# A change to a kernel

A Trainium2 kernel in raw Bass. Each change is traced through the code before it is run; then its result is given, and at the end why.

## The inputs

From the reference program:

~~~python
D_MODEL = 2048
BATCH = 1
SEQ = 256
DEPTH = 2
CHUNK = 64
N_MEM = 256
HEAD_DIM = 64
A_HEADS = 16
A_LEFT_CHUNKS = 8
A_BAND = (A_LEFT_CHUNKS + 1) * CHUNK
REL_CLIP = 128
B_HEADS = 16
B_KV_HEADS = 2
B_GROUP = B_HEADS // B_KV_HEADS
B_WINDOW = 128
B_LEFT_CHUNKS = B_WINDOW // CHUNK - 1
ROPE_THETA = 10000.0
A_W = A_HEADS * HEAD_DIM
B_QW = B_HEADS * HEAD_DIM
B_KW = B_KV_HEADS * HEAD_DIM
ATT_IN = 3 * A_W + B_QW + 2 * B_KW
ATT_OUT = A_W + B_QW
D_RNN = D_MODEL
RNN_BLOCKS = 16
RNN_BLOCK_W = D_RNN // RNN_BLOCKS
RNN_CONV = 4
LRU_C = 8.0
XA_HEADS = 4
XA_HEAD_DIM = 128
XA_W = XA_HEADS * XA_HEAD_DIM
D_FF = 5632
FFN_CONV = 3
EPS = 1e-6
N_ATT = (DEPTH + 1) // 2
N_REC = DEPTH // 2
kernel_name = "hybrid_chunked_relpos_swa_sink_rglru_convffn"
~~~

The reference program's inputs, by name, type and shape:

~~~text
x: float32 [1, 256, 2048]
mem: float32 [1, 256, 2048]
att_norm: float32 [1, 2048]
att_w_in: float32 [1, 2048, 4352]
att_a_qnorm: float32 [1, 64]
att_a_knorm: float32 [1, 64]
att_a_relbias: float32 [1, 16, 257]
att_b_qnorm: float32 [1, 64]
att_b_knorm: float32 [1, 64]
att_b_sinks: float32 [1, 16]
att_w_out: float32 [1, 2048, 2048]
rec_norm: float32 [1, 2048]
rec_w_in: float32 [1, 2048, 4096]
rec_conv_w: float32 [1, 4, 2048]
rec_conv_b: float32 [1, 2048]
rec_gate_a_w: float32 [1, 16, 128, 128]
rec_gate_a_b: float32 [1, 2048]
rec_gate_x_w: float32 [1, 16, 128, 128]
rec_gate_x_b: float32 [1, 2048]
rec_lambda: float32 [1, 2048]
rec_w_out: float32 [1, 2048, 2048]
mem_norm: float32 [2048]
xa_norm: float32 [2, 2048]
xa_wq: float32 [2, 2048, 512]
xa_wkv: float32 [2, 2048, 1024]
xa_qnorm: float32 [2, 128]
xa_knorm: float32 [2, 128]
xa_wo: float32 [2, 512, 2048]
ffn_norm: float32 [2, 2048]
ffn_w_up: float32 [2, 2048, 11264]
ffn_conv_w: float32 [2, 3, 11264]
ffn_conv_b: float32 [2, 11264]
ffn_w_down: float32 [2, 5632, 2048]
~~~

## The kernel

This version passes the check below. Parts that the changes do not touch are left out, as marked.

~~~python
import concourse.bass as bass
from concourse import mybir
from contextlib import ExitStack
import numpy as np
P = 128
D_MODEL, SEQ, N_MEM = 2048, 256, 256
KT = D_MODEL // P
TT = SEQ // P
CHUNK, HEAD_DIM = 64, 64
A_HEADS, B_HEADS, B_KV_HEADS, REL_CLIP = 16, 16, 2, 128
XA_HEADS, XA_DIM = 4, 128
XA_W = XA_HEADS * XA_DIM
A_W = A_HEADS * HEAD_DIM
D_FF = 5632
FT = D_FF // P
# ... lines 16 to 18 left out
SLOTS = 4
UE = 1024
COLS = 512
NEG = -1e30
SQ = 32
TOK_DOWN = FT // 2
X_TURNS = {8: (0, 0), 9: (0, 1), 10: (1, 0), 11: (1, 1)}
U_FULL = KT // 2
# ... lines 27 to 41 left out
HALO, RUN = 4, 4 + CHUNK
UP_ITER = FT // 4
MOVES = 16 * 16
FIRST_UNITS = [(b, u) for u in range(U_FULL - 2) for b in range(2)] + [(b, u) for b in range(2) for u in (U_FULL - 2, U_FULL - 1)]
FIRST_SQUARES = {1: (0,), 2: (1,), 3: (2, 3), 4: (4,), 5: (5, 6), 6: (7,)}
FIRST_ADDS = {5: ((0, 2, 2),), 7: ((4, 6, 2),), 8: ((0, 4, 2),), 9: ((0, 1, 1),)}
# ... lines 48 to 53 stand in the diff
        self.sem, self.n, self.i, self.per, self.at = sem, 0, None, 0, 0
    def mark(self, ins):
        ins.then_inc(self.sem, 1)
        self.n += 1
        return self.n
    def need(self, eng, n):
        eng.wait_ge(self.sem, n if self.i is None else n + self.i * self.per)
    def link(self, eng, ins):
        self.need(eng, self.mark(ins))
    def enter(self, i, per):
        self.i, self.per, self.at = i, per, self.n
# ... lines 65 to 67 left out
def trunk(nc, t):
    F, R = mybir.dt.float32, mybir.dt.float32r
    ALU, ACT, X = mybir.AluOpType, mybir.ActivationFunctionType, mybir.AxisListType.X
    ctx = ExitStack()
    with ctx:
        top = [(nc.sbuf_base + 63) // 64 * 64]
        def at(name, offset, shape, dt=F):
            return nc.alloc_sbuf_tensor_at(name, [P] + shape, dt, offset=offset)
        def size(shape):
            n = 4
            for s in shape:
                n *= s
            return (n + 31) // 32 * 32
# ... lines 81 to 84 left out
        def sem(name):
            return ctx.enter_context(nc.semaphore(name))
        XT = top[0]
        xT = sb("xT", [KT, SEQ])
        XG = top[0]
        xg_hl = sb("xg_hl", [KT, 2, SEQ], R)
        xg_hi, xg_lo = xg_hl[:, :, 0, :], xg_hl[:, :, 1, :]
        raw = sb("raw", [SLOTS, UE])
        w_hi = sb("w_hi", [SLOTS, UE], R)
        w_lo = sb("w_lo", [SLOTS, UE], R)
        AR = top[0]
        a_hl = sb("a_hl", [FT, 2, SEQ], R)
        a_hi, a_lo = a_hl[:, :, 0, :], a_hl[:, :, 1, :]
        y_iter = at("y_iter", AR, [UP_ITER, 4, 2, SEQ])
        y_hl = y_iter[:, :, :, :, :].rearrange("p i k h n -> p (i k) h n")
        R1 = AR + size([KT, 2, SEQ])
        R2 = R1 + size([FT - KT, SEQ])
        FFN = top[0]
        UT, ZT = FFN, FFN + size([4, 4, RUN])
        u_t = sb("u_t", [4, 4, RUN])
        z_t = sb("z_t", [4, 4, RUN])
        y_up = at("y_up", UT, [TT, COLS])
        u_dn = at("u_dn", UT, [TT, 4, 4, SQ])
        z_dn = at("z_dn", ZT, [4, TT, 4, SQ])
        kmem = [at("kmem0", FFN, [XA_HEADS, N_MEM]), sb("kmem1", [XA_HEADS, N_MEM])]
        vmem = [at("vmem0", FFN + 4096, [TT, XA_W]), sb("vmem1", [TT, XA_W])]
# ... lines 111 to 116 stand in the diff
        ones = sb("ones", [P])
        gains = sb("gains", [7, KT])
        fconv = sb("fconv", [FT * 2 * 4])
        rconst = sb("rconst", [KT, 8])
# ... lines 121 to 126 left out
        assert top[0] <= nc.sbuf_usable_end, (top[0], nc.sbuf_usable_end)
        memT = at("memT", FFN, [KT, N_MEM])
# ... lines 129 to 170 left out
        sqrt_t = at("sqrt_t", R1 + 20544, [4, SEQ])
        a_rec = at("a_rec", R2, [4, SEQ])
        u_rec = at("u_rec", R2 + 4096, [4, SEQ])
        g_rec = at("g_rec", R2 + 8192, [4, SEQ])
# ... lines 175 to 180 stand in the diff
        hi_done, lo_done, pe_unit = sem("hi_done"), sem("lo_done"), sem("pe_unit")
        gains_in, table_in, bias_in = sem("gains_in"), sem("table_in"), sem("bias_in")
        half_in, hi_half, ident_in = sem("half_in"), sem("hi_half"), sem("ident_in")
        mem_in = [sem(f"mem_in{j}") for j in range(4)]
# ... lines 185 to 198 left out
        proj_free = sem("proj_free")
# ... lines 200 to 202 left out
        up_out, zt_ready, ut_in, halo_done = sem("up_out"), sem("zt_ready"), sem("ut_in"), sem("halo_done")
        tap_done, mid_done, conv_done, gelu_done = sem("tap_done"), sem("mid_done"), sem("conv_done"), sem("gelu_done")
        g_ready, g_hi, g_lo = sem("g_ready"), sem("g_hi"), sem("g_lo")
# ... lines 206 to 208 left out
        a_ready, sqrt_ready, ix_ready, m_ready = sem("a_ready"), sem("sqrt_ready"), sem("ix_ready"), sem("m_ready")
        u_ready, h_ready, gp_ready = sem("u_ready"), sem("h_ready"), sem("gp_ready")
        ry_ready, ry_hi, ry_lo = sem("ry_ready"), sem("ry_hi"), sem("ry_lo")
        sp_exp, sp_done = sem("sp_exp"), sem("sp_done")
# ... lines 213 to 218 stand in the diff
        for name, n in (("tok", N_TOK), ("mem", N_MEMP), ("out0", N_OUT), ("xq0", N_XQ), ("xo0", N_XO), ("up0", N_UP), ("down0", N_DOWN),
                        ("rec", N_REC), ("out1", N_OUT), ("xq1", N_XQ), ("xo1", N_XO), ("up1", N_UP), ("down1", N_DOWN)):
            first[name] = c
# ... lines 222 to 227 stand in the diff
                        ("xo1", N_BLOCKS), ("down1", N_BLOCKS)):
            fblock[name] = n
            n += k
        cblock = {"rec": 0}
# ... lines 232 to 234 left out
        TOK = ["aq", "aq", "ak", "ak", "bkv", "bq", "bq", "av", "av"]
# ... lines 236 to 256 left out
        def times(k, i, per):
            return k if i is None else k + i * per
        def split_hi(act, c, i=None, per=0):
            s = c % SLOTS
            act.wait_ge(raw_full[s], times(16 * (c // SLOTS + 1), i, 16 * (per // SLOTS)))
            if c >= SLOTS:
                act.wait_ge(pe_unit, times(c - SLOTS + 1, i, per))
            nc.scalar.activation(w_hi[:, s, :], raw[:, s, :], ACT.Copy).then_inc(hi_done, 1)
        def split_lo(dve, c, i=None, per=0):
            s = c % SLOTS
# ... lines 267 to 272 stand in the diff
            for k in range(nk):
                if middle and k == nk // 2:
                    middle()
                w = slice(k * P, (k + 1) * P)
                for q, (a, b) in enumerate(((w_hi, hi), (w_hi, lo), (w_lo, hi))):
                    last = nc.tensor.matmul(ps[:, bank, 0:SEQ], a[:, s, w], b[:, k0 + k, :],
                                            start=start and k == 0 and q == 0, stop=stop and k == nk - 1 and q == 2)
            last.then_inc(pe_unit, 1)
        def pair_part(pe, c, k0, ks, x, bank, start, stop, i=None, per=0, ready=None, done=True):
            s = c % SLOTS
            pe.wait_ge(lo_done, times(c + 1, i, per))
# ... lines 284 to 296 left out
            if done:
                last.then_inc(pe_unit, 1)
        def pair_unit(pe, c, k0, x, bank, start, stop, i=None, per=0, ready=None):
            pair_part(pe, c, k0, range(4), x, bank, start, stop, i, per, ready)
        def sum_part(pe, c, ks, x, bank, ready, done=True):
            s = c % SLOTS
            pe.wait_ge(lo_done, c + 1)
# ... lines 304 to 310 left out
            if done:
                last.then_inc(pe_unit, 1)
        def token_unit(pe, c, k0, nk, hi, lo, bank, start, stop, ready=None, bank_free=None, i=None, per=0):
            s, n = c % SLOTS, UE // nk
            if c == 0:
                pe.wait_ge(hi_half, 1)
            else:
                pe.wait_ge(hi_done, times(c + 1, i, per))
            for k in range(nk):
                if ready:
                    ready(k0 + k)
                if c == 0 and k == 1:
                    pe.wait_ge(hi_done, 1)
                for tt in range(TT):
                    if bank_free and k == 0:
                        bank_free(tt)
                    for q, a in enumerate((hi, lo)):
                        nc.tensor.matmul(ps[:, bank + tt, 0:n], a[:, k0 + k, tt * P:tt * P + P], w_hi[:, s, k * n:k * n + n],
                                         start=start and k == 0 and q == 0, stop=False)
            pe.wait_ge(lo_done, times(c + 1, i, per))
            for k in range(nk):
                for tt in range(TT):
                    last = nc.tensor.matmul(ps[:, bank + tt, 0:n], hi[:, k0 + k, tt * P:tt * P + P], w_lo[:, s, k * n:k * n + n],
                                            start=False, stop=stop and k == nk - 1)
            last.then_inc(pe_unit, 1)
# ... lines 336 to 370 left out
        def bcast_act(act, n):
            act.wait_ge(rbc_ps, BC.index(n) + 1)
            nc.scalar.activation(r_bc[:, :], ps[:, 6, 0:SEQ], ACT.Copy).then_inc(rbc_ready, 1)
        def sum_squares(pool, src, tiles):
            ch = chains["pool"]
# ... lines 376 to 386 left out
        def _(sp):
            def unit(s, c):
                sp.dma_start(raw[:, s, :], t["w_stream"][c, :, :] if isinstance(c, int) else
                             t["w_stream"][bass.ds(c, 1), :, :].rearrange("a p n -> (a p) n")).then_inc(raw_full[s], 16)
            def x_part(j):
                k0, k1 = X_PARTS[j], X_PARTS[j + 1]
                sp.dma_start(xT[:, k0:k1, :], t["x_t"][:, k0:k1, :]).then_inc(x_in[j], 16)
            def tables(some):
                for dst, name in some:
                    sp.dma_start(dst, t[name]).then_inc(table_in if some is TABLES else ident_in, 16)
            half = UE // 2
            sp.dma_start(raw[:, 0, 0:half], t["w_stream"][0, :, 0:half]).then_inc(half_in, 16)
            x_part(0)
            sp.dma_start(raw[:, 0, half:UE], t["w_stream"][0, :, half:UE]).then_inc(raw_full[0], 16)
# ... lines 401 to 407 left out
            for c in range(SLOTS, 4 * SLOTS):
                sp.wait_ge(lo_done, c - SLOTS + 1)
# ... lines 410 to 414 left out
            sp.wait_ge(first_used, 2)
            tables(TABLES)
            def units(c0, c1):
                with sp.Fori(c0 // SLOTS, c1 // SLOTS) as i:
                    for s in range(SLOTS):
                        sp.wait_ge(lo_done, i * SLOTS + (s + 1 - SLOTS))
                        unit(s, i * SLOTS + s)
            x_moved = first["up1"] + 6 * SLOTS
            units(4 * SLOTS, x_moved)
            sp.wait_ge(xz_ready, len(X_TURNS))
            sp.wait_ge(xsq_ready, SQ_BEFORE["xo1"] + N_BLOCKS)
            for b in range(4):
                if b:
                    units(x_moved + (b - 1) * SLOTS, x_moved + b * SLOTS)
# ... lines 429 to 435 stand in the diff
                    sp.dma_start(t["out_t"][n, tt, :, :], x_tok[:, n, tt, :]).then_inc(out_done, 16)
            sp.wait_ge(out_done, 16 * 4 * TT)
        def flat(ap):
            return ap.rearrange("p a n -> p (a n)")
        def tiles_at(buf, first_tile, n, i=None, per=0):
            if i is None:
                return flat(buf[:, first_tile:first_tile + n, :])
            return flat(buf[:, bass.ds(i * per + first_tile, n), :])
        def pair_tiles(buf, first_tile, n, i=None, per=0):
            if i is None or isinstance(i, int):
# ... lines 446 to 462 left out
        AFTER = {"out0": XA0, "xo0": FFN0, "out1": XA1, "xo1": FFN1}
        UNITS = {"out0": U_BLOCK, "out1": U_BLOCK, "xo0": U_XA_OUT, "xo1": U_XA_OUT}
# ... lines 465 to 478 left out
        def _(pe):
            def transposes(nb):
# ... lines 481 to 489 left out
                for ft in range(B_KV_HEADS if kv else 4):
                    for tt in range(TT):
                        src = y_sq[:, tt, ft * P:(ft + 1) * P] if kv else y_tok[:, nb % 2, tt, ft * P:(ft + 1) * P]
# ... lines 493 to 519 left out
            def scores(g):
# ... lines 521 to 527 left out
                for j, tile in ((0, 0), (2, 0), (0, 1), (2, 1), (1, 1), (3, 1), (1, 0), (3, 0)):
                    part = slice((j % 2) * 64, (j % 2) * 64 + 64)
# ... lines 530 to 593 left out
            def out_section(name, ready, scale, base):
                units, c0 = UNITS[name], first[name]
# ... lines 596 to 598 left out
                def blocks(i, qs):
                    for q in qs:
                        pe.wait_ge(proj_free, times(fblock[name] + q + 1, i, 4))
                        for u in range(units):
                            pair_unit(pe, c0 + q * units + u, 4 * u, a_hl, 2 * (q % 2), u == 0, u == units - 1,
                                      i, 4 * units, tile_there)
# ... lines 605 to 622 left out
            def cross_attention(l):
                n, c0 = XA_NORM[l], first[f"xq{l}"]
                def head_scores(h):
                    pe.wait_ge(xq_ready, 4 * l + h + 1)
                    for tt in range(TT):
                        tok = slice(tt * P, (tt + 1) * P)
# ... lines 629 to 631 left out
                    for tt in range(TT):
                        tok = slice(tt * P, (tt + 1) * P)
# ... lines 634 to 654 left out
                pe.wait_ge(proj_free, fblock[f"xo{l}"] + 1)
                for u, (h, half) in enumerate(XQ_ORDER):
                    if h == 2 and half == 0:
                        pe.wait_ge(proj_free, fblock[f"xo{l}"] + 2)
# ... lines 659 to 683 left out
                for pos, (kind, j) in enumerate(WOVEN):
                    if kind == "x" and j >= 2:
                        if j >= 4:
                            pe.wait_ge(proj_free, fblock[f"xo{l}"] + 2 + (0, 2, 4, 5)[j - 4] + 1)
                        out_part(j, range(XA_HEADS))
                    if kind == "u":
                        if j == 0:
                            pe.wait_ge(proj_free, fblock[f"xo{l}"] + 2 + 1 + 1)
# ... lines 692 to 694 left out
            def up_section(l):
                c0 = first[f"up{l}"]
                def body(i):
                    for half in range(1 if i is None else 0, 2):
                        if i is None:
                            pe.wait_ge(proj_free, fblock[f"xo{l}"] + 2 + 3 + 1)
                        else:
                            pe.wait_ge(up_out, times(TT * (2 * l * UP_ITER + half - 1), i, 2 * TT))
                        for u in range(8):
                            token_unit(pe, c0 + 8 * half + u, 2 * u, 2, xg_hi, xg_lo, UP_BANK[half], u == 0, u == 7, None, None, i, U_UP)
                body(None)
                with pe.Fori(1, UP_ITER) as i:
                    body(i)
            def last_section():
                c0 = first["down1"]
# ... lines 710 to 725 stand in the diff
                    tok = slice(tt * P, (tt + 1) * P)
                    for k in range(2):
                        for q, (x, w) in enumerate(((a_hi, w_hi), (a_lo, w_hi), (a_hi, w_lo))):
                            last = nc.tensor.matmul(ps[:, 2 + tt, :], x[:, k0 + k, tok], w[:, s, k * COLS:(k + 1) * COLS],
                                                    start=False, stop=k == 1 and q == 2)
                    last.then_inc(tile_ps, 1)
            def down_section():
                def value_there(k):
                    if k % 4 == 0:
                        pe.wait_ge(g_lo, k // 4 + 1)
                for n in range(4):
                    if n < 2:
                        pe.wait_ge(proj_free, fblock["down0"] + n + 1)
# ... lines 739 to 750 left out
            def rec_section():
                c0, f0 = first["rec"], fblock["rec"]
                def block_units(half, c, i, hook=None, ready=None):
                    for u in range(2 * U_BLOCK):
                        q, k = 2 * half + u // U_BLOCK, 4 * (u % U_BLOCK)
                        if k == 0:
                            pe.wait_ge(proj_free, times(f0 + q + 1, i, 4))
# ... lines 758 to 795 left out
        def _(act):
            ch = chains["act"]
# ... lines 798 to 823 left out
            for c in range(N_TOK):
# ... lines 825 to 828 left out
                if c in EVAC:
# ... lines 830 to 836 left out
                    for tt in range(TT):
                        src, cols = ps[:, 2 * (b % 2) + tt, :], COLS
                        if TOK[b] == "bkv":
                            ch.link(act, A(bv[:, tt, :], src[:, P:2 * P], ACT.Copy, scale=r_tok[:, ATT, tt:tt + 1]))
                            cols = P
# ... lines 842 to 847 left out
                if c in EVAC and b in NORMED:
                    cols = P if TOK[b] == "bkv" else COLS
# ... lines 850 to 855 left out
                for nb, b in enumerate(NORMED):
                    if c == TURN[b] + 1:
                        act.wait_ge(yT_ps, nb + 1)
                        aux = 4 + 2 * (nb % 2)
                        for e in range(1 if TOK[b] == "bkv" else 2):
                            src = ps[:, aux + e, :]
# ... lines 862 to 887 left out
            def exps(g):
# ... lines 889 to 894 left out
                for x in range(8):
                    cols = slice(x * SEQ + (0 if g < 4 else CHUNK), (x + 1) * SEQ) if x < 4 else slice(4 * SEQ + (x - 4) * P, 4 * SEQ + (x - 3) * P)
# ... lines 897 to 934 left out
            def out_section(name):
                units, c0, n = UNITS[name], first[name], AFTER[name]
                def body(i, c0, b0):
                    for pos in range(4 * units):
# ... lines 939 to 943 left out
                        if q is not None:
                            act.wait_ge(xsq_used, times(SQ_BEFORE[name] + b0 + q, i, 4))
                            act.wait_ge(proj_free, times(fblock[name] + b0 + q + 3, i, 4))
                            for m in range(2):
                                k = 2 * (b0 + q) + m
                                dst = xg_hi[:, k, :] if i is None else flat(xg_hi[:, bass.ds(i * 8 + k, 1), :])
                                src = xT[:, k, :] if i is None else flat(xT[:, bass.ds(i * 8 + k, 1), :])
                                A(dst, src, ACT.Copy, scale=column(gains_flat, GAIN[n] * KT + k, i, 8)).then_inc(xg_h, 1)
                            part = 2 * (q % 2)
# ... lines 953 to 1000 left out
            def woven(l):
                c0, n, name = first[f"xo{l}"], (FFN0, FFN1)[l], f"xo{l}"
                for pos, (kind, j) in enumerate(WOVEN):
                    split_hi(act, c0 + pos + SLOTS)
                    if kind == "x":
# ... lines 1006 to 1009 left out
                        part = 2 * (j % 2)
# ... lines 1011 to 1037 left out
            def value_slot(l, i, u):
                if isinstance(i, int) and i == UP_ITER:
                    if u == VALUE_AT:
                        taps(l, i, 1, 1, range(4))
                    if u == VALUE_AT + 2:
                        value_hi(l, i, 1)
                    return
                if u in (VALUE_AT, VALUE_AT + 1):
                    x = 2 * (u - VALUE_AT)
                    taps(l, i, 1, 1, (x, x + 1))
                if u == VALUE_AT + 3:
                    value_hi(l, i, 1)
# ... lines 1050 to 1073 left out
            def rec_step(i, u):
# ... lines 1075 to 1108 left out
                if u == 13:
                    act.wait_ge(ry_ready, times(1, i, 1))
                    A(pair_tiles(a_hi, 0, 4, i, 4), u_rec[:, :, :], ACT.Copy).then_inc(ry_hi, 1)
            def down_tiles(n):
                act.wait_ge(pe_unit, first["down0"] + TOK_DOWN * (n + 1))
                if n:
                    act.wait_ge(proj_free, fblock["down0"] + 2 + n)
                else:
                    act.wait_ge(conv_done, 8 * UP_ITER)
                for tt in range(TT):
                    A(y_up[:, tt, :], ps[:, 2 * (n % 2) + tt, :], ACT.Copy).then_inc(dn_out, 1)
            def x_hi(n):
                act.wait_ge(proj_free, fblock["down0"] + 2 + n + 1)
# ... lines 1122 to 1135 left out
            def rec_section():
# ... lines 1137 to 1145 left out
                def body(i):
                    for u in range(2 * U_FULL):
                        rec_step(i, u)
                        split_hi(act, c0 + U_FULL + u + SLOTS, i, 2 * U_FULL)
# ... lines 1150 to 1152 left out
                for u in range(U_FULL):
                    rec_step(3, u)
                    split_hi(act, c0 + 7 * U_FULL + u + SLOTS)
            out_section("out0")
            cross_attention(0)
            up_section(0)
            down_section()
            rec_section()
# ... lines 1161 to 1170 stand in the diff
            V = nc.vector
            def low(dst, src, gain, hi, count):
                V.scalar_tensor_tensor(dst, src, gain, hi.bitcast(F), ALU.mult, ALU.subtract).then_inc(count, 1)
            def mem_tile(k):
                dve.wait_ge(mem_hi, k + 1)
                low(a_lo[:, k, :], memT[:, k, :], gains[:, GAIN[MEM], k:k + 1], a_hi[:, k, :], mem_lo)
# ... lines 1177 to 1179 left out
            def x_add(at, x, n):
                src = x_sq_first[:, x:x + n, :]
                dve.wait_ge(first_sq, x + n)
                V.tensor_tensor(x_sq_first[:, at:at + n, :], x_sq_first[:, at:at + n, :], src, ALU.add).then_inc(first_used, 1)
# ... lines 1184 to 1190 left out
            def mean_squares(nb, squares, hd):
# ... lines 1192 to 1197 left out
                V.tensor_scalar(ss[:, 0:TT * nh], ss[:, 0:TT * nh], 1.0 / hd, EPS, ALU.mult, ALU.add).then_inc(yvar_ready, 1)
            def by_head(nb, nh, hd):
                return rq[:, nb % 2, 0:TT * nh].rearrange("p (t h) -> p t h", t=TT).unsqueeze(3).to_broadcast([P, TT, nh, hd])
            for c in range(N_TOK):
# ... lines 1202 to 1214 left out
                if c == 9:
                    dve.wait_ge(first_used, 4)
                    V.tensor_tensor(acc[:, :], x_sq_first[:, 0, 0:SEQ], x_sq_first[:, 0, SEQ:2 * SEQ], ALU.add).then_inc(acc_ready, 1)
# ... lines 1218 to 1221 left out
                for nb, b in enumerate(NORMED):
                    hd, kv = HEAD_DIM, TOK[b] == "bkv"
                    cols = P if kv else COLS
# ... lines 1225 to 1228 left out
                    if c == EVAC[b] + 2:
                        dve.wait_ge(yrq_ready, nb + 1)
                        ins = V.tensor_tensor(y4, y4, by_head(nb, nh, hd), ALU.mult)
                        if b < 4:
                            ins.then_inc(yn_ready, 1)
# ... lines 1234 to 1250 left out
            def softplus():
                dve.wait_ge(sp_exp, 1)
                z, s1, s2, p = lam[:, 1, :], lam[:, 2, :], lam[:, 3, :], lam[:, 4, :]
# ... lines 1254 to 1355 left out
            def out_section(name):
                units, c0, n = UNITS[name], first[name], AFTER[name]
                def body(i, c0, b0):
                    if i is not None:
                        ch.enter(i, 4)
                    for pos in range(4 * units):
# ... lines 1362 to 1365 left out
                        if q is not None:
                            dve.wait_ge(pe_unit, times(c + 1, i, 4 * units))
                            x = tiles_at(xT, 2 * (b0 + q), 2, i, 8).rearrange("p (a n) -> p a n", a=2)
                            bank = 4 if name == "out1" and b0 == 0 and q == 2 else 2 * (q % 2)
# ... lines 1370 to 1372 left out
                        if q is not None:
                            dve.wait_ge(proj_free, times(fblock[name] + b0 + q + 3, i, 4))
                            for m in range(2):
                                k = 2 * (b0 + q) + m
                                dve.wait_ge(xg_h, times(XG_BEFORE[n] + k + 1, i, 8))
                                if i is None:
                                    dst, src, hi = xg_lo[:, k, :], xT[:, k, :], xg_hi[:, k, :]
                                else:
                                    dst, src, hi = (flat(z[:, bass.ds(i * 8 + k, 1), :]) for z in (xg_lo, xT, xg_hi))
# ... lines 1382 to 1461 left out
            def up_turn(l, i, half):
# ... lines 1463 to 1465 left out
                for tt in range(TT):
                    dve.wait_ge(up_out, times(TT * b + tt + 1, i, 2 * TT))
                    V.transpose(z_t[:, :, :, HALO:RUN].rearrange("p b k (i t) -> p t (b k) i", t=TT)[:, tt, :, :],
                                y_up[:, tt, :].rearrange("p (c j) -> p c j", j=SQ)).then_inc(zt_ready, 1)
            def conv(l, i, back, half, tiles):
# ... lines 1471 to 1473 left out
                for j, count in ((1, mid_done), (0, conv_done)):
                    for m in tiles:
                        dve.wait_ge(tap_done if j else mid_done, times(4 * b + m + 1, i, 8))
                        y = chunks(y_tile(half, m - 4 * back, i))
                        V.scalar_tensor_tensor(y, u_t[:, :, m, HALO - 2 + j:RUN - 2 + j], column(fconv, 4 * (4 * (1 - half) + m) - 32 * back + j, i, 32),
                                               y, ALU.mult, ALU.add).then_inc(count, 1)
            def product(l, i, back):
                b = l * UP_ITER - back
                dve.wait_ge(conv_done, times(8 * b + 8, i, 8))
                dve.wait_ge(gelu_done, times(b + 1, i, 1))
                gate, value = (pair_tiles(y_hl[:, :, half, :], -4 * back, 4, i, 4) for half in range(2))
                V.tensor_tensor(value, value, gate, ALU.mult).then_inc(g_ready, 1)
            def value_lo(l, i, back):
                dve.wait_ge(g_hi, times(l * UP_ITER - back + 1, i, 1))
                V.tensor_tensor(pair_tiles(a_lo, -4 * back, 4, i, 4), pair_tiles(y_hl[:, :, 1, :], -4 * back, 4, i, 4),
                                pair_tiles(a_hi, -4 * back, 4, i, 4).bitcast(F), ALU.subtract).then_inc(g_lo, 1)
            def value_slot(l, i, u):
                if isinstance(i, int) and i == UP_ITER:
                    if u == VALUE_AT:
                        conv(l, i, 1, 1, range(4))
                    if u == VALUE_AT + 1:
                        product(l, i, 1)
                    if u == VALUE_AT + 2:
                        value_lo(l, i, 1)
                    return
                if u in (VALUE_AT, VALUE_AT + 1):
                    x = 2 * (u - VALUE_AT)
                    conv(l, i, 1, 1, (x, x + 1))
                if u == VALUE_AT + 2:
                    product(l, i, 1)
                if u == VALUE_AT + 4:
                    value_lo(l, i, 1)
            def up_section(l):
# ... lines 1507 to 1525 left out
                with dve.Fori(2, UP_ITER) as i:
                    body(i)
            def x_turn(tt, half):
# ... lines 1529 to 1547 stand in the diff
                    V.tensor_tensor(x, x, ps[:, 2 + tt, :], ALU.add).then_inc(tile_done, 1)
            def rec_block(i, q):
                dve.wait_ge(cross_ready, times(cblock["rec"] + q + 1, i, 4))
                if q in (2, 3) and i is not None:
                    dve.wait_ge(ry_ready, i)
                part = 2 * (q % 2)
                dst = g_rec[:, part:part + 2, :] if q in (2, 3) else c_buf[:, part:part + 2, 3:3 + SEQ]
                V.tensor_tensor(dst, cross[:, :, :], ps[:, part:part + 2, 0:SEQ], ALU.add).then_inc(proj_free, 1)
                if q in (1, 3):
                    dve.wait_ge(proj_free, times(fblock["rec"] + q + 3, i, 4))
                    dst = g_rec[:, :, :] if q == 3 else c_buf[:, :, 3:3 + SEQ]
                    V.tensor_tensor(dst, dst, r_bc[:, :].unsqueeze(1).to_broadcast([P, 4, SEQ]),
                                    ALU.mult).then_inc(g_scaled if q == 3 else c_scaled, 1)
            def rec_taps(i, j):
                for m in range(4):
# ... lines 1563 to 1566 left out
                    V.scalar_tensor_tensor(xr[:, m, :], c_buf[:, m, j:j + SEQ], column(rconst_flat, 8 * m + j, i, 32),
                                           xr[:, m, :], ALU.mult, ALU.add).then_inc(tap_ready if j else xr_ready, 1)
            def rec_scan(i, u):
                a, s, x = flat(a_rec[:, :, :]), flat(sqrt_t[:, :, :]), flat(u_rec[:, :, :])
                if u == 9:
# ... lines 1572 to 1575 left out
                    V.scalar_tensor_tensor(x, a, 1.0, s, ALU.add, ALU.mult).then_inc(m_ready, 1)
# ... lines 1577 to 1589 left out
                if u == 13:
                    dve.wait_ge(ry_hi, times(1, i, 1))
                    V.tensor_tensor(pair_tiles(a_lo, 0, 4, i, 4), u_rec[:, :, :], pair_tiles(a_hi, 0, 4, i, 4).bitcast(F),
                                    ALU.subtract).then_inc(ry_lo, 1)
# ... lines 1594 to 1599 left out
            def down_turn(n):
                if n:
                    dve.wait_ge(du_in, MOVES * n)
                else:
                    dve.wait_ge(ut_in, 2 * UP_ITER * MOVES)
# ... lines 1605 to 1618 left out
            def x_lo(tiles):
# ... lines 1620 to 1673 left out
        def _(pool):
            ch = chains["pool"]
            G = nc.gpsimd
# ... lines 1677 to 1702 left out
            for nb, b in enumerate(NORMED):
# ... lines 1704 to 1712 left out
                if nb == 3:
                    G.engine_nop().then_inc(acc_ready, 1)
# ... lines 1715 to 1722 left out
            def out_section(name):
# ... lines 1724 to 1726 left out
                with pool.Fori(0, N_BLOCKS // 2) as i:
                    ch.enter(i, 2)
                    for q in range(2):
# ... lines 1730 to 1735 left out
                        G.tensor_tensor(total, total, squares[1], ALU.add).then_inc(xsq_used, 1)
                    ch.leave(N_BLOCKS // 2)
                pool.wait_ge(xsq_used, SQ_BEFORE[name] + N_BLOCKS + 1)
                G.engine_nop().then_inc(acc_ready, 1)
                if n not in XA_NORM:
                    stats_pool(pool, n)
            def cross_attention(l):
                stats_pool(pool, XA_NORM[l])
                for h in range(XA_HEADS):
                    pool.wait_ge(xvar_ready, 4 * l + h + 1)
                    G.tensor_tensor(xs[:, 2, h, :], xs[:, 1, h, :], neg_half[:, 0:TT], ALU.pow).then_inc(xrq_ready, 1)
            def halos(l):
                def moves(i, half):
                    pool.wait_ge(zt_ready, times(TT * (2 * l * UP_ITER + half + 1), i, 2 * TT))
# ... lines 1750 to 1754 left out
                def halo(i, half):
                    pool.wait_ge(ut_in, times(MOVES * (2 * l * UP_ITER + half + 1), i, 2 * MOVES))
                    one = ones[:, 0:24].rearrange("p (a k n) -> p a k n", a=3, k=4)
                    G.tensor_tensor(u_t[:, 1:4, :, HALO - 2:HALO], u_t[:, 0:3, :, RUN - 2:RUN], one, ALU.mult).then_inc(halo_done, 1)
# ... lines 1759 to 1762 left out
            def down_section():
                pool.wait_ge(ssq_ps, REC)
                ch.link(pool, G.memset(acc[:, :], 0.0))
                for n in range(4):
# ... lines 1767 to 1769 left out
                            for a in range(4):
                                pool.dma_start(u_dn[SQ * b:SQ * b + SQ, :, a, :, :].rearrange("p t k i -> p t (k i)"),
                                               z_dn[SQ * a:SQ * a + SQ, b, :, :, :].rearrange("p t k i -> p t (k i)")).then_inc(du_in, 16)
                    pool.wait_ge(proj_free, fblock["down0"] + 2 + n + 1)
# ... lines 1774 to 1779 stand in the diff
            def gate_inputs(i):
                pool.wait_ge(i_ready, times(4, i, 4))
                G.tensor_tensor(flat(i_gate[:, :, :]), flat(i_gate[:, :, :]), flat(xr[:, :, :]), ALU.mult).then_inc(ix_ready, 1)
# ... lines 1783 to 1786 left out
            pool.wait_ge(g_lo, UP_ITER)
            pool.dma_start(fconv[:, :], t["fconv1"]).then_inc(fconv_in, 16)
            down_section()
            pool.wait_ge(pe_unit, first["rec"])
# ... lines 1791 to 1793 left out
                pool.wait_ge(gates_ps, i)
                gate_load(i)
                gate_inputs(i)
            out_section("out1")
# ... lines 1798 to 1803 stand in the diff
        return w.reshape(k // (nk * P), nk, P, cols // n, n).transpose(3, 0, 2, 1, 4).reshape(-1, P, nk * n)
    def in_runs(w):
        return w.reshape(w.shape[0], -1, 4, 4, SQ).transpose(0, 1, 3, 2, 4).reshape(w.shape[0], -1)
    def by_squares(w):
        return w.reshape(-1, KT, 4, SQ).transpose(0, 2, 1, 3).reshape(-1, D_MODEL)
    def pairs(w, n, swap=False):
        k, cols = w.shape
        w = w.reshape(k, 2, cols // 2 // n, n)
        if swap:
            w = w[:, ::-1]
        return w.transpose(0, 2, 1, 3).reshape(k, cols)
# ... lines 1815 to 1817 left out
    parts = [qk[[U_FULL * b + u for b, u in FIRST_UNITS]], qk[len(FIRST_UNITS):], blocks(w_in[:, 4 * A_W:], 4, 2 * P),
             blocks(w_in[:, 3 * A_W:4 * A_W], 2, COLS), blocks(w_in[:, 2 * A_W:3 * A_W], 2, COLS),
             blocks(a["xa_wkv"][0], 2, COLS), blocks(a["xa_wkv"][1], 2, COLS), blocks(a["att_w_out"][0], 4, 2 * P)]
    for l in range(2):
        if l:
            parts += [blocks(pairs(a["rec_w_in"][0], COLS, swap=True), 4, 2 * P)]
            wo = blocks(a["rec_w_out"][0], 4, 2 * P)
            parts += [wo[[U_BLOCK * q + u for q, u in OUT1_ORDER]], wo[len(OUT1_ORDER):]]
        xq = blocks(a["xa_wq"][l], 8, P)
        xq = xq[[2 * h + half for h, half in XQ_ORDER]]
        xo, up = blocks(a["xa_wo"][l], 4, 2 * P), blocks(in_runs(pairs(a["ffn_w_up"][l], COLS, swap=True)), 2, COLS)
        woven = np.stack([(xo if kind == "x" else up)[j] for kind, j in WOVEN])
# ... lines 1830 to 1836 stand in the diff
def _by_tile(v):
    v = v.reshape(-1, v.shape[-1] // P, P)
    return v.transpose(2, 1, 0)
def _arrays(inp):
    a = {k: np.asarray(v) for k, v in inp.items()}
# ... lines 1842 to 1889 left out
~~~

## The check

Each version is built for the chip and then run in the instruction-level simulator with its race detector on. The run must end, and the outputs must be finite and agree with the reference within bounds. A version can fail by a data race, a semaphore race, a deadlock, NaN or inf, wrong values, a read of memory that it has not written, or a refusal by the build. The simulator fills memory that was never written with NaN and refuses most reads of bytes that still belong to an earlier tile.

## Change 1, to the kernel above

~~~diff
--- before.py
+++ after.py
@@ -48,6 +48,10 @@
 MEM_SUMS = {1: (0,), 2: (1, 2), 3: (3,)}
 XO_BANK = (0, 4, 2, 6, 0, 2, 0, 2)
 UP_BANK = (4, 6)
+PAIRED = 8
+LAST_ORDER = [[("c", u) for u in range(8, 12)] + [x for j in range(PAIRED) for x in (("s", j), ("c", 12 + j))] + [("c", 20), ("c", 21)],
+              [("c", 8)] + [x for j in range(PAIRED) for x in (("s", j), ("c", 9 + j))] + [("c", u) for u in range(17, 22)]]
+FORMS_AT = {4: 0, 13: 1, 19: 2, 25: 3}
 XQ_ORDER = [(0, 0), (1, 0), (0, 1), (2, 0), (1, 1), (3, 0), (2, 1), (3, 1)]
 class Chain:
     def __init__(self, sem):
@@ -111,6 +115,7 @@
         kmem_tok = [at("kmem_tok0", FFN, [TT, XA_W]), at("kmem_tok1", FFN + 2 * size([4, 4, RUN]), [TT, XA_W])]
         acc = sb("acc", [SEQ])
         rb = at("rb", top[0], [TT, P])
+        u_sum = at("u_sum", top[0], [COLS])
         sq = sb("sq", [SEQ])
         r_bc = sb("r_bc", [SEQ])
         ident = sb("ident", [P])
@@ -175,6 +180,10 @@
         gate_w = at("gate_w", R2 + 12288, [2, 4, P])
         x_turned = at("x_turned", AR + size([FT - 9, 2, SEQ]), [4, TT, KT, SQ])
         x_tok = at("x_tok", XT, [4, TT, COLS])
+        t_raw = at("t_raw", FFN + 2 * size([4, 4, RUN]), [2, UE])
+        a_f = at("a_f", XG, [2 * PAIRED, TT, 2, P])
+        s_f = at("s_f", XG, [PAIRED, 4, 2, P])
+        s_hl = at("s_hl", XG, [PAIRED, 4, 2, P], R)
         cross = at("cross", AR + size([FT - 1, 2, SEQ]), [2, SEQ])
         ps = ctx.enter_context(nc.psum_tensor("ps", [P, 8, COLS], F))
         raw_full = [sem(f"raw_full{s}") for s in range(SLOTS)]
@@ -213,6 +222,8 @@
         xz_ready, x_tok_in, tile_ps, tile_done = sem("xz_ready"), sem("x_tok_in"), sem("tile_ps"), sem("tile_done")
         dn_out, dz_ready, du_in, dt_ps = sem("dn_out"), sem("dz_ready"), sem("du_in"), sem("dt_ps")
         out_done = sem("out_done")
+        form_made, form_hi, form_lo = sem("form_made"), sem("form_hi"), sem("form_lo")
+        wsum_ready, p1_out, sum_done = sem("wsum_ready"), sem("p1_out"), sem("sum_done")
         chains = {n: Chain(sem(f"{n}_self")) for n in ("act", "dve", "pool")}
         first = {}
         c = 0
@@ -222,6 +233,24 @@
             assert c % SLOTS == 0
             c += n
         N_UNITS = c
+        LAST, SPLITS, RAW_OF = [], [], {}
+        c, n = first["down1"], 0
+        for q in range(2):
+            for kind, u in LAST_ORDER[q]:
+                LAST.append((q, kind, u, first["down1"] + len(SPLITS), n))
+                if kind == "c":
+                    SPLITS += [("w", c), ("w", c + 1)]
+                else:
+                    SPLITS += [("w", c), ("h", c + 1), ("t", n, 0), ("t", n, 1)]
+                    RAW_OF[n] = c
+                    n += 1
+                c += 2
+        assert c == N_UNITS
+        END = first["down1"] + len(SPLITS)
+        SPLIT_OF = {x[1]: first["down1"] + j for j, x in enumerate(SPLITS) if x[0] != "t"}
+        WSUM_SPLIT = {(x[1], x[2]): first["down1"] + j for j, x in enumerate(SPLITS) if x[0] == "t"}
+        SUMS_AT = {WSUM_SPLIT[PAIRED * (q + 1) - 1, 1] + SLOTS + j: (q, j) for q in range(2) for j in range(3)}
+        ADDS_AT = {e + b + SLOTS: (2 * q + b, e + b) for q, kind, u, e, _ in LAST if u == TOK_DOWN - 1 for b in range(2)}
         fblock = {}
         n = 0
         for name, k in (("out0", N_BLOCKS), ("xo0", N_BLOCKS), ("down0", 4), ("rec", 16), ("out1", N_BLOCKS),
@@ -267,6 +296,23 @@
             dve.wait_ge(hi_done, times(c + 1, i, per))
             nc.vector.tensor_tensor(w_lo[:, s, :], raw[:, s, :], w_hi[:, s, :].bitcast(F),
                                     ALU.subtract).then_inc(lo_done, 1)
+        def last_hi(act, e):
+            s, x = e % SLOTS, SPLITS[e - first["down1"]]
+            cols = slice(COLS if x[0] == "h" else 0, UE)
+            if x[0] == "t":
+                act.wait_ge(wsum_ready, 2 * x[1] + x[2] + 1)
+                src = t_raw[:, x[2], :]
+            else:
+                act.wait_ge(raw_full[x[1] % SLOTS], 16 * (x[1] // SLOTS + 1))
+                src = raw[:, x[1] % SLOTS, cols]
+            act.wait_ge(pe_unit, e - SLOTS + 1)
+            nc.scalar.activation(w_hi[:, s, cols], src, ACT.Copy).then_inc(hi_done, 1)
+        def last_lo(dve, e):
+            s, x = e % SLOTS, SPLITS[e - first["down1"]]
+            cols = slice(COLS if x[0] == "h" else 0, UE)
+            src = t_raw[:, x[2], :] if x[0] == "t" else raw[:, x[1] % SLOTS, cols]
+            dve.wait_ge(hi_done, e + 1)
+            nc.vector.tensor_tensor(w_lo[:, s, cols], src, w_hi[:, s, cols].bitcast(F), ALU.subtract).then_inc(lo_done, 1)
         def feature_unit(pe, c, k0, nk, hi, lo, bank, start, stop, middle=None):
             s = c % SLOTS
             pe.wait_ge(lo_done, c + 1)
@@ -429,7 +475,14 @@
                 for a in range(4):
                     sp.dma_start(x_tok[SQ * a:SQ * a + SQ, b, :, :].rearrange("p t n -> p (t n)"),
                                  x_turned[SQ * b:SQ * b + SQ, a, :, :, :].rearrange("p t k j -> p (t k j)")).then_inc(x_tok_in, 16)
-            units(x_moved + 3 * SLOTS, N_UNITS)
+            units(x_moved + 3 * SLOTS, first["down1"])
+            for c in range(first["down1"], N_UNITS):
+                old = c - SLOTS
+                sp.wait_ge(lo_done, SPLIT_OF.get(old, old) + 1)
+                for n, c0 in RAW_OF.items():
+                    if old in (c0, c0 + 1):
+                        sp.wait_ge(wsum_ready, 2 * n + 2)
+                unit(c % SLOTS, c)
             for n in range(4):
                 for tt in range(TT):
                     sp.wait_ge(tile_done, TT * n + tt + 1)
@@ -710,16 +763,53 @@
                 def value_there(k):
                     if k % 4 == 0:
                         pe.wait_ge(g_lo, UP_ITER + k // 4 + 1)
-                for n in range(4):
-                    if n < 2:
-                        pe.wait_ge(proj_free, fblock["down1"] + n + 1)
-                    else:
-                        pe.wait_ge(tile_done, TT * (n - 1))
-                    bank = 2 * (n % 2)
-                    for u in range(TOK_DOWN - (n == 3)):
-                        token_unit(pe, c0 + TOK_DOWN * n + u, 2 * u, 2, a_hi, a_lo, bank, u == 0, u == TOK_DOWN - 1,
-                                   value_there if n == 0 else None)
-                c = N_UNITS - 1
+                def product(e, cols, form, bank, start, stop, done):
+                    x_hi, x_lo = form
+                    s = e % SLOTS
+                    if done is None:
+                        for q, x in enumerate((x_hi, x_lo)):
+                            nc.tensor.matmul(ps[:, bank, :], x, w_hi[:, s, cols], start=start and q == 0, stop=False)
+                        return None
+                    return nc.tensor.matmul(ps[:, bank, :], x_hi, w_lo[:, s, cols], start=False, stop=stop)
+                def paired(u, e, n):
+                    j = n % PAIRED
+                    first_cols, second_cols = slice(0, COLS), slice(COLS, UE)
+                    def a_part(k, tt):
+                        tok = slice(tt * P, (tt + 1) * P)
+                        return a_hi[:, 2 * u + k, tok], a_lo[:, 2 * u + k, tok]
+                    def s_part(f):
+                        return s_hl[:, u, f, 0, :], s_hl[:, u, f, 1, :]
+                    if j % 2 == 0:
+                        pe.wait_ge(form_lo, min(n // 2, PAIRED // 2 - 1) + 1)
+                    if j == 0:
+                        if n:
+                            pe.wait_ge(sum_done, 1)
+                        else:
+                            pe.wait_ge(up_out, TT * 4 * UP_ITER)
+                    work = (((first_cols, a_part(0, 0), 4), (second_cols, a_part(1, 0), 0)),
+                            ((second_cols, s_part(3), 2),),
+                            ((first_cols, s_part(0), 5), (second_cols, s_part(1), 6)),
+                            ((first_cols, s_part(2), 7), (second_cols, a_part(1, 1), 1)))
+                    for x, products in enumerate(work):
+                        pe.wait_ge(hi_done, e + x + 1)
+                        for cols, form, bank in products:
+                            product(e + x, cols, form, bank, j == 0 and bank >= 4, False, None)
+                        pe.wait_ge(lo_done, e + x + 1)
+                        for cols, form, bank in products:
+                            last = product(e + x, cols, form, bank, False, j == PAIRED - 1 and bank >= 4, True)
+                        last.then_inc(pe_unit, 1)
+                pe.wait_ge(proj_free, fblock["down1"] + 2)
+                for q, kind, u, e, n in LAST:
+                    if kind == "s":
+                        paired(u, e, n)
+                        continue
+                    begin, end = u == PAIRED, u == TOK_DOWN - 1
+                    for b in range(2):
+                        if q and b and end:
+                            continue
+                        token_unit(pe, e + b, 2 * u, 2, a_hi, a_lo, 2 * b, begin, end, value_there if q == 0 and b == 0 else None,
+                                   (lambda tt, b=b: pe.wait_ge(tile_done, 2 * b + tt + 1)) if q and begin else None)
+                c = END - 1
                 s, k0 = c % SLOTS, FT - 2
                 pe.wait_ge(lo_done, c + 1)
                 for tt in range(TT):
@@ -1161,10 +1251,22 @@
             out_section("out1")
             cross_attention(1)
             up_section(1)
-            for c in range(first["down1"], N_UNITS - SLOTS):
-                split_hi(act, c + SLOTS)
-                if c < first["down1"] + 9:
-                    value_slot(1, UP_ITER, c - first["down1"])
+            for e in range(first["down1"] + SLOTS, END):
+                pos = e - SLOTS - first["down1"]
+                if e in SUMS_AT and SUMS_AT[e][1] == 0:
+                    q = SUMS_AT[e][0]
+                    act.wait_ge(pe_unit, e - SLOTS + 1)
+                    if q:
+                        act.wait_ge(sum_done, q)
+                    A(u_sum[:, :], ps[:, 4, :], ACT.Copy).then_inc(p1_out, 1)
+                last_hi(act, e)
+                if pos < 9:
+                    value_slot(1, UP_ITER, pos)
+                if pos in FORMS_AT:
+                    b = FORMS_AT[pos]
+                    act.wait_ge(form_made, b + 1)
+                    A(s_hl[:, 2 * b:2 * b + 2, :, 0, :].rearrange("p a f n -> p (a f) n"),
+                      s_f[:, 2 * b:2 * b + 2, :, 1, :].rearrange("p a f n -> p (a f) n"), ACT.Copy).then_inc(form_hi, 1)
         @block.vector
         def _(dve):
             ch = chains["dve"]
@@ -1529,19 +1631,48 @@
                 ks = slice(half * KT // 2, (half + 1) * KT // 2)
                 V.transpose(x_turned[:, :, tt, ks, :].rearrange("p a k j -> p k a j"),
                             xT[:, ks, tt * P:(tt + 1) * P].rearrange("p k (a i) -> p k a i", a=4)).then_inc(xz_ready, 1)
+            def tile_adds(n):
+                for tt in range(TT):
+                    x = x_tok[:, n, tt, :]
+                    V.tensor_tensor(x, x, ps[:, 2 * (n % 2) + tt, :], ALU.add).then_inc(tile_done, 1)
+            def product_sums(q, part):
+                n0, n1 = 2 * q, 2 * q + 1
+                if part == 0:
+                    ch.link(dve, V.tensor_tensor(x_tok[:, n0, 0, :], x_tok[:, n0, 0, :], ps[:, 4, :], ALU.add))
+                    dve.wait_ge(p1_out, q + 1)
+                    ch.link(dve, V.tensor_tensor(u_sum[:, :], u_sum[:, :], ps[:, 6, :], ALU.add))
+                    ch.link(dve, V.tensor_tensor(x_tok[:, n1, 0, :], x_tok[:, n1, 0, :], u_sum[:, :], ALU.add))
+                if part == 1:
+                    ch.link(dve, V.tensor_tensor(u_sum[:, :], u_sum[:, :], ps[:, 7, :], ALU.add))
+                    x = x_tok[:, n0:n1 + 1, 1, :]
+                    ch.link(dve, V.tensor_tensor(x, x, u_sum[:, :].unsqueeze(1).to_broadcast([P, 2, COLS]), ALU.add))
+                if part == 2:
+                    x = x_tok[:, n1, :, :]
+                    ins = V.tensor_tensor(x, x, ps[:, 5, :].unsqueeze(1).to_broadcast([P, TT, COLS]), ALU.add)
+                    ins.then_inc(sum_done, 1)
+                    dve.wait_ge(sum_done, q + 1)
             def last_section():
                 c0 = first["down1"]
-                for c in range(c0, N_UNITS):
-                    n, u = (c - c0) // TOK_DOWN, (c - c0) % TOK_DOWN
-                    if u == 0 and n:
-                        dve.wait_ge(pe_unit, c)
-                        for tt in range(TT):
-                            x = x_tok[:, n - 1, tt, :]
-                            V.tensor_tensor(x, x, ps[:, 2 * (n - 1) % 4 + tt, :], ALU.add).then_inc(tile_done, 1)
-                    if c + SLOTS < N_UNITS:
-                        split_lo(dve, c + SLOTS)
-                    if c < c0 + 9:
-                        value_slot(1, UP_ITER, u)
+                for e in range(c0 + SLOTS, END + SLOTS):
+                    pos = e - SLOTS - c0
+                    if e in SUMS_AT:
+                        q, part = SUMS_AT[e]
+                        dve.wait_ge(pe_unit, WSUM_SPLIT[PAIRED * (q + 1) - 1, 1] + 1)
+                        product_sums(q, part)
+                    if e in ADDS_AT and ADDS_AT[e][0] < 3:
+                        n, done = ADDS_AT[e]
+                        dve.wait_ge(pe_unit, done + 1)
+                        tile_adds(n)
+                    if e < END:
+                        last_lo(dve, e)
+                    if pos < 9:
+                        value_slot(1, UP_ITER, pos)
+                    if pos in FORMS_AT:
+                        b = FORMS_AT[pos]
+                        dve.wait_ge(form_hi, b + 1)
+                        V.tensor_tensor(s_hl[:, 2 * b:2 * b + 2, :, 1, :].rearrange("p a f n -> p (a f) n"),
+                                        s_f[:, 2 * b:2 * b + 2, :, 1, :].rearrange("p a f n -> p (a f) n"),
+                                        s_hl[:, 2 * b:2 * b + 2, :, 0, :].rearrange("p a f n -> p (a f) n").bitcast(F), ALU.subtract).then_inc(form_lo, 1)
                 for tt in range(TT):
                     dve.wait_ge(tile_ps, tt + 1)
                     x = x_tok[:, 3, tt, :]
@@ -1774,6 +1905,39 @@
                     sum_squares(pool, xT, range(4 * n, 4 * n + 4))
                 G.engine_nop().then_inc(acc_ready, 1)
                 stats_pool(pool, REC)
+            def forms(b):
+                if b == 0:
+                    pool.wait_ge(pe_unit, first["down1"])
+                    pool.wait_ge(g_lo, UP_ITER + PAIRED // 2)
+                ch.link(pool, G.tensor_tensor(a_f[:, 4 * b:4 * b + 4, :, 0, :],
+                                              a_hi[:, 4 * b:4 * b + 4, :].rearrange("p k (t n) -> p k t n", t=TT).bitcast(F),
+                                              a_lo[:, 4 * b:4 * b + 4, :].rearrange("p k (t n) -> p k t n", t=TT).bitcast(F), ALU.add))
+                a11, a21, a12, a22 = (s_f[:, 2 * b:2 * b + 2, f, 0, :] for f in range(4))
+                s1, s2, s3, s4 = (s_f[:, 2 * b:2 * b + 2, f, 1, :] for f in range(4))
+                ch.link(pool, G.tensor_tensor(s1, a21, a22, ALU.add))
+                ch.link(pool, G.tensor_tensor(s2, s1, a11, ALU.subtract))
+                G.tensor_tensor(s3, a11, a21, ALU.subtract)
+                G.tensor_tensor(s4, a12, s2, ALU.subtract).then_inc(form_made, 1)
+            def weight_sums(n):
+                c = RAW_OF[n]
+                (b11, b21), (b12, b22) = ((raw[:, x % SLOTS, 0:COLS], raw[:, x % SLOTS, COLS:UE]) for x in (c, c + 1))
+                (t1, t2), (t3, t4) = ((t_raw[:, h, 0:COLS], t_raw[:, h, COLS:UE]) for h in range(2))
+                for x in (c, c + 1):
+                    pool.wait_ge(raw_full[x % SLOTS], 16 * (x // SLOTS + 1))
+                if n:
+                    pool.wait_ge(lo_done, WSUM_SPLIT[n - 1, 0] + 1)
+                ch.link(pool, G.tensor_tensor(t1, b12, b11, ALU.subtract))
+                G.tensor_tensor(t2, b22, t1, ALU.subtract).then_inc(wsum_ready, 1)
+                if n:
+                    pool.wait_ge(lo_done, WSUM_SPLIT[n - 1, 1] + 1)
+                G.tensor_tensor(t3, b22, b12, ALU.subtract)
+                pool.wait_ge(wsum_ready, 2 * n + 1)
+                G.tensor_tensor(t4, b21, t2, ALU.subtract).then_inc(wsum_ready, 1)
+            def last_section():
+                for n in RAW_OF:
+                    if n < PAIRED // 2:
+                        forms(n)
+                    weight_sums(n)
             def gate_load(i):
                 src = t["gate_w"][:, 0, :, :, :] if i is None else t["gate_w"][:, bass.ds(i, 1), :, :, :].rearrange("p q w m n -> p (q w) m n")
                 pool.dma_start(gate_w[:, :, :, :], src).then_inc(gate_w_in, 16)
@@ -1798,6 +1962,7 @@
             cross_attention(1)
             out_section("xo1")
             halos(1)
+            last_section()
 def _stream(inp):
     def blocks(w, nk, n):
         k, cols = w.shape
@@ -1830,7 +1995,10 @@
         parts += [xq, woven, up[len(WOVEN) - N_XO:]]
         down = a["ffn_w_down"][l]
         down = by_squares(down) if l else np.concatenate([in_runs(down[:, :3 * COLS]), down[:, 3 * COLS:]], 1)
-        parts += [blocks(down, 2, COLS)]
+        down = blocks(down, 2, COLS)
+        if l:
+            down = down[[TOK_DOWN * (2 * q + b) + u for q in range(2) for _, u in LAST_ORDER[q] for b in range(2)]]
+        parts += [down]
     return np.ascontiguousarray(np.concatenate(parts, 0))
 def _feature_major(x):
     return np.ascontiguousarray(x.T.reshape(-1, P, x.shape[0]).transpose(1, 0, 2))
~~~

### Trace

1. Hunks in order.
   - Constants: `PAIRED`, `LAST_ORDER`, `FORMS_AT`.
   - `u_sum` at `top[0]`, 2048 bytes, over `rb`, `sq` and `r_bc`.
   - `t_raw` after `z_t`; `a_f`, `s_f`, `s_hl` at `XG`.
   - Semaphores `form_made`, `form_hi`, `form_lo`, `wsum_ready`, `p1_out`, `sum_done`.
   - Tables `LAST`, `SPLITS`, `RAW_OF`, `SUMS_AT`, `ADDS_AT`.
   - `last_hi` and `last_lo` replace the split pair for down1.
   - SP loads down1 one unit at a time.
   - PE: `product`, `paired`, a new order, banks 0 to 7.
   - ACT: copy of bank 4 into `u_sum`, and the form high parts.
   - DVE: `tile_adds`, `product_sums`, the form low parts.
   - Pool: `forms`, `weight_sums`.
   - Host stream: down1 reordered.

2. Numbering. Each half has 22 entries: q=0 has 4 + 16 + 2, q=1 has 1 + 16 + 5. With two units each that is 88, so `assert c == N_UNITS` holds. Splits relative to down1: q=0 has c8..c11 at 0..7, s0 at 8..11, c12 at 12..13, sj at 8+6j, s7 at 50..53, c19 at 54..55, c20 at 56..57, c21 at 58..59. q=1 has c8 at 60..61, s0 at 62..65, s7 at 104..107, c21 at 118..119; END is 120. The host index `TOK_DOWN * (2 * q + b) + u` walks the same order.

3. Is the algebra right? `a_f` index (k, t) becomes `s_f` index (u, f) with f = 2*(k%2)+t, so f=0..3 is a11, a21, a12, a22 as unpacked. S1..S4 are the Winograd sums. T1, T2, T3 are standard and `t4 = b21 - t2` is the negative. Banks: P1 in 4, P2 in 0, S4·B22 in 2, P5 in 5, P6 in 6, P7 in 7, and A22·t4 (negative P4) in 1. The sums give C11 += P1, C12 += P1+P6+P5, C21 += P1+P6+P7, C22 += P1+P6+P7+P5. All four match, so the values are right.

4. Are the accumulation groups sound? Banks 4 to 7 start only at j == 0 with `start=j == 0 and bank >= 4`. Banks 0 to 3 start at u == 8 through `begin`, which precedes every s entry in both halves. One group per bank is open, so no clear hits a neighbour. For n=0 the wait is `up_out >= TT * 4 * UP_ITER`, the whole count of both layers; for n=8 it is `sum_done >= 1`.

5. Weight sums and raw. Trip n=0 has units at offsets 8 and 9, and Pool waits both `raw_full`. `t1` is linked before `t2`, and `t4` waits `wsum_ready, 2 * n + 1`. For n=1, overwriting `t_raw` waits `lo_done, WSUM_SPLIT[n - 1, 0] + 1`, and each low split follows its high split by `hi_done`. SP reloads a paired slot only after `wsum_ready >= 2n+2` and the split in `SPLIT_OF`. `h` touches only columns 512 to 1023, the half PE reads from that slot. Closed.

6. Does `t_raw` or `XG` overlay live data? `t_raw` takes 8192 bytes, exactly `kmem1` and `vmem1`. The first Pool write comes after `pool.wait_ge(pe_unit, first["down1"])`, so PE has finished cross attention and up1. `XG` holds 16·2·256 floats, and `a_f` has 16·2·2·128, the same 8192 floats. `forms` reads tiles 0..15 after `g_lo >= UP_ITER + 4`, four tiles a count. The high part overwrites slot 0, whose readers end at `form_made`; the low part is in place in slot 1 after `form_hi`.

7. Can forms deadlock? Pool runs forms0, sums0, forms1, sums1 and so on. ACT waits `form_made` 1 after split 8, 2 after split 17, 3 after split 23, 4 after split 29. Sums1, needed by splits 16 and 17, waits only on the low splits 10 and 11, and forms1 stands before it. PE needs `form_lo` 1, 2, 3, 4 at splits 8, 20, 32, 44. Each comes in the ACT and DVE streams before the first split that waits for PE's split in question (the first form before split 12), so there is no cycle.

8. Half change. The sums of q=0 stand at splits 57 to 59, the adds at 62 and 63. PE at split 60 waits `tile_done >= 1`; DVE reaches that add after low split 61, whose high split waited on split 57. No circle. At the end, `ADDS_AT` for n=2 is 122, inside the range to 124; PE skips the matmul of split 119 and the closing code does it, counted by `tile_ps`. The `x_tok_in` wait is among left-out lines; the old loop had none printed either, so nothing here moves it visibly.

9. Bank 4 at the sums. ACT at split 57 has `act.wait_ge(pe_unit, e - SLOTS + 1)`, which is split 53 done, then `A(u_sum[:, :], ps[:, 4, :], ACT.Copy).then_inc(p1_out, 1)`. DVE has `dve.wait_ge(pe_unit, WSUM_SPLIT[...] + 1)`, the same count, then `V.tensor_tensor(x_tok[:, n0, 0, :], x_tok[:, n0, 0, :], ps[:, 4, :], ALU.add)`. Does something order these two? `dve.wait_ge(p1_out, q + 1)` stands after that add, not before. The chain link orders DVE only with itself. ACT for q=0 has no wait on DVE past earlier splits; for q=1 its `sum_done` wait names the previous half. DVE's last wait on ACT is `hi_done` for split 56, issued before the copy.

10. Both engines are thus released by one increment and read all 128 partitions of the same bank together, 512 columns each. The Trainium skill's PSUM page says a ScalarE read against a VectorE read on one bank and quadrant raises the collision error, reads against reads included, with wrong data. It asks for a semaphore by bank.

11. The remaining bank users: bank 6, 7 and 5 reads are DVE alone after PE finished; PE meanwhile writes banks 0 to 3, and returns to 4 to 7 only after `sum_done`. `u_sum` is rewritten in q=1 only after `sum_done >= 1`. Each DVE instruction has at most one PSUM input, which is legal.

12. Weighing. Indices, algebra, overlays and waits for data all close. The one access pair left open is the read of bank 4 by ACT and DVE, unordered in both halves. No bytes are written by either, so whether it is reported rests on the check treating a bank conflict between reads as a race. The forecast is a PSUM bank conflict, with a pass as the alternative.

Verdict before the run: it fails with a data race (chance of passing: 42 in 100).

### Result

The version read memory that it had not written, or went out of bounds.

~~~text
RuntimeError: Attempt to read data for sbuf tensor s_f_135 (id: 92) accessed memory that's potentially conflicting with
  - a_f_134 (line 79, 
~~~

## Trying a fix

The message refuses a read through `s_f_135`, id 92, because its bytes may belong to `a_f_134`; the text is cut after "line 79, ". Both tensors are allocated at `XG` and both span 8192 floats per partition. In `forms`, Pool writes the sums of `a_hi` and `a_lo` through `a_f`, then reads the same bytes through `s_f` as `a21` and `a22` for `s1`. No write through `s_f` comes between, so the separate allocation of `a_f` in the change sets the fault off. Step 6 compared sizes but not ownership. A repair has to give the writer and the reader one tensor. Making `a_f` a view of `s_f` does so for all four groups. `s_hl` can stay separate: its halves are read after writes through it, as `a_hl` is beside `y_iter`. `u_sum` and `t_raw` are written and read under their own names.

~~~diff
--- before.py
+++ after.py
@@ -182,6 +182,6 @@
         x_tok = at("x_tok", XT, [4, TT, COLS])
         t_raw = at("t_raw", FFN + 2 * size([4, 4, RUN]), [2, UE])
-        a_f = at("a_f", XG, [2 * PAIRED, TT, 2, P])
         s_f = at("s_f", XG, [PAIRED, 4, 2, P])
+        a_f = s_f[:, :, :, :, :].rearrange("p u (k t) h n -> p (u k) t h n", t=TT)
         s_hl = at("s_hl", XG, [PAIRED, 4, 2, P], R)
         cross = at("cross", AR + size([FT - 1, 2, SEQ]), [2, SEQ])
~~~

The view keeps every address: k and t of `a_f` still map to f = 2*(k%2)+t, so the write and the reads now name `s_f`. No count or space changes. The in-place step from `s_f` to `s_hl` repeats the pattern of `value_lo`. The first fault may have hidden the conflict of steps 9 and 10, where ACT and DVE read bank 4 with no order between them. That is the main risk, so a pass is only somewhat likelier than a failure. Chance of passing: 60 in 100.

The patched version failed with a data race.

~~~text
PsumBankConflict: PSUM bank conflict (core 0): DVE READ(ps) and the earlier Activation READ(ps) both use PSUM bank 4, partitions 0-31, and nothing orders them: the earlier instruction is Activation instruction #1538 and engine DVE is only synchronized with Activation instructions through #1537. Two engines may not access one 2048-byte PSUM bank within the same 32-partition quadrant at the same time, reads included and whether or not their bytes overlap (here partitions 0-127 on Activation and 0-127 on DVE): the bank is one single-ported RAM per partition and the hardware does not arbitrate. On trn2 the NEFF runs to completion and NRT reports TRAINIUM_NC_ERROR_TYPE_PSUM_COLLISION (NRT_EXEC_COMPLETED_WITH_ERR, code 1004), a colliding read can return corrupted data and a colliding Activation or DVE write is mostly dropped; measured for every pairing of a PE write, an Activation read or write and a DVE read or write in one block, clean across quadrants and across banks. Order the two with a semaphore wait, or put them on different banks. (neuron-cc's scheduler fences such pairs, in a pas
~~~

### A second try, on top of the first

The first fault is gone: the run gets past `forms`, and a second fault that it hid now shows, the one in steps 9 and 10. The message, cut at "in a pas", names a DVE READ of `ps` after Activation instruction #1538 on bank 4, with DVE synchronized only through #1537. That fits the copy from `ps[:, 4, :]` into `u_sum`, against the first add in `product_sums`. Both engines are released by the same `pe_unit` count, and `dve.wait_ge(p1_out, q + 1)` stands after that add. The change put it there, guarding only `u_sum`. A repair can order the two reads. Moving the wait above the add does so in both halves, since the function serves both. Banks 5, 6 and 7 are read there by DVE alone.

~~~diff
--- before.py
+++ after.py
@@ -1639,6 +1639,6 @@
                 n0, n1 = 2 * q, 2 * q + 1
                 if part == 0:
+                    dve.wait_ge(p1_out, q + 1)
                     ch.link(dve, V.tensor_tensor(x_tok[:, n0, 0, :], x_tok[:, n0, 0, :], ps[:, 4, :], ALU.add))
-                    dve.wait_ge(p1_out, q + 1)
                     ch.link(dve, V.tensor_tensor(u_sum[:, :], u_sum[:, :], ps[:, 6, :], ALU.add))
                     ch.link(dve, V.tensor_tensor(x_tok[:, n1, 0, :], x_tok[:, n1, 0, :], u_sum[:, :], ALU.add))
~~~

ACT marks `p1_out` on the copy itself, so DVE reads bank 4 only once that read has completed. The copy waits for PE and, in the second half, for `sum_done` of the first half, never for the add it now precedes, so no cycle forms. Counts stay the same. PE reuses bank 4 only after `sum_done`, which follows both reads. A later fault in the second half or in left-out lines remains possible, but the traced counts close. Chance of passing: 82 in 100.

The patched version passed the check.

The pass confirms both hunks together, and try 1's run showed that the first removes the ownership refusal; the patched version was not run on a chip. The view only quiets the check over unchanged accesses. The moved wait cures the bank 4 collision in both halves and gives up the overlap of the ACT copy with the first DVE add. The second hunk was never run without the first. Nothing of the product scheme is undone.

## Why change 1 failed

The rule that decides the first message is the check's own: bytes belong to the tensor through which they were last written, whatever their address. The kernel before the change had neither `a_f` nor `s_f`, so this write and read under two names came with the change. Writing through the view changes no address, value or wait. On a chip the read would find the intended floats, since `ch.link` makes Pool wait for the write, so this fault is the checker's alone (not run on a chip).

The second fault is of the chip. By the PSUM page of the Trainium skill, two engines may not be in one bank and quadrant at once, reads included, so a wait that protects only the SBUF destination is not enough. Before the change, DVE did the down1 adds out of PSUM and no printed ACT line of that section read PSUM.

The trace in hindsight. Step 6 stopped short: its sizes and waits hold, but they do not settle which tensor owns the bytes. It counted `a_f` as "the same 8192 floats" as the region and followed the readers and writers by address, as step 3 had mapped (k, t) onto f. Neither asked under which tensor the bytes were written. The kernel's own `y_hl`, made by `rearrange` from `y_iter`, showed the form that keeps one name. Step 12's claim that the overlays close falls with it.

Steps 9 and 10 were right, and the run of the first try bore them out once `forms` no longer stopped the program. Step 12 left open whether a conflict between two reads is reported; it is. The patched version has the wait on `p1_out` in front of the first add. The split numbers and waits in steps 2, 5, 7 and 8 hold, except that step 7 says the second weight sums wait "only" on low splits 10 and 11. They also wait for `raw_full` of their two units; SP's loads of those wait only on earlier splits and on the first weight sums, so that closes no cycle.

To carry over. When a change lays several named tensors over one address and writes through one to read through another, check the name of the last writer of each byte read, not only the address and the order. A rearranged view of one tensor keeps the name. In PSUM, order any two engines that use one bank within the same 32-partition quadrant, even when both only read.
